# A change to a kernel

A Trainium2 kernel in raw Bass. Each change is traced through the code before it is run; then its result is given, and at the end why.

## The inputs

From the reference program:

~~~python
D_MODEL = 1024
BATCH = 1
SEQ = 512
DEPTH = 2
PLE_DIM = 256
HEAD_DIM = 64
CHUNK = 128
A_HEADS = 4
A_WIDTH = A_HEADS * HEAD_DIM
B_HEADS = 6
B_WIDTH = B_HEADS * HEAD_DIM
RET_THETA = 10000.0
C_HEADS = 6
C_KV_HEADS = 2
C_GROUP = C_HEADS // C_KV_HEADS
C_WIDTH = C_HEADS * HEAD_DIM
C_KV_WIDTH = C_KV_HEADS * HEAD_DIM
WINDOW = 128
ROPE_THETA = 500000.0
ROPE_DIM = HEAD_DIM // 4
MIX_WIDTH = A_WIDTH + B_WIDTH + C_WIDTH
IN_SIZES = (A_WIDTH, A_WIDTH, B_WIDTH, B_WIDTH, B_WIDTH, B_WIDTH, C_WIDTH, C_KV_WIDTH, C_KV_WIDTH)
IN_WIDTH = 2 * A_WIDTH + 4 * B_WIDTH + C_WIDTH + 2 * C_KV_WIDTH
D_FF = ((8 * D_MODEL + 3 * 256 - 1) // (3 * 256)) * 256
EPS = 1e-6
NEG_INF = -1e30
kernel_name = 'hymba_style_gmlp_retention_swa_hybrid'
_drawn_inputs = setup_inputs
def setup_inputs(seed: int = 0) -> dict:
    key = jax.random.key(seed)
    ks = jax.random.split(key, 19)
    f32 = jnp.float32
    def nrm(k, shape, scale):
        return jax.random.normal(k, shape, f32) * scale
    def gain(k, shape):
        return 1.0 + 0.1 * jax.random.normal(k, shape, f32)
    return {
        'x': nrm(ks[0], (BATCH, SEQ, D_MODEL), 1.0),
        'p': nrm(ks[1], (DEPTH, BATCH, SEQ, PLE_DIM), 1.0),
        'norm_mix_pre': gain(ks[2], (DEPTH, D_MODEL)),
        'w_in': nrm(ks[3], (DEPTH, D_MODEL, IN_WIDTH), D_MODEL ** -0.5),
        'gmlp_ln_w': gain(ks[4], (DEPTH, A_WIDTH)),
        'gmlp_ln_b': nrm(ks[5], (DEPTH, A_WIDTH), 0.02),
        'gmlp_ws': nrm(ks[6], (DEPTH, A_HEADS, CHUNK, CHUNK), CHUNK ** -0.5),
        'gmlp_bs': 1.0 + nrm(ks[7], (DEPTH, A_HEADS, CHUNK), 0.1),
        'ret_gn_w': gain(ks[8], (DEPTH, B_WIDTH)),
        'attn_sinks': nrm(ks[9], (DEPTH, C_HEADS), 0.5),
        'w_out': nrm(ks[10], (DEPTH, MIX_WIDTH, D_MODEL), MIX_WIDTH ** -0.5),
        'norm_mix_post': gain(ks[11], (DEPTH, D_MODEL)),
        'norm_ffn_pre': gain(ks[12], (DEPTH, D_MODEL)),
        'w_ffn_in': nrm(ks[13], (DEPTH, D_MODEL, 2 * D_FF), D_MODEL ** -0.5),
        'w_ffn_out': nrm(ks[14], (DEPTH, D_FF, D_MODEL), D_FF ** -0.5),
        'norm_ffn_post': gain(ks[15], (DEPTH, D_MODEL)),
        'w_ple_gate': nrm(ks[16], (DEPTH, D_MODEL, D_MODEL), D_MODEL ** -0.5),
        'w_ple_proj': nrm(ks[17], (DEPTH, PLE_DIM, D_MODEL), PLE_DIM ** -0.5),
        'ple_norm': gain(ks[18], (DEPTH, D_MODEL)),
    }
def setup_inputs(seed=0):
    import zlib
    import numpy as np
    out = dict(_drawn_inputs(seed))
    spreads = {}
    factors = {'gmlp_ln_b': 6.022, 'attn_sinks': 3.251}
    for name, (base, spread) in spreads.items():
        noise = np.random.default_rng([zlib.crc32(name.encode()), seed]).standard_normal(out[name].shape)
        drawn = base * np.exp(spread * noise) if base else spread * noise
        out[name] = jnp.asarray(drawn.astype(out[name].dtype))
    for name, factor in factors.items():
        out[name] = (out[name] * factor).astype(out[name].dtype)
    return out
~~~

## The kernel

This version passes the check below. Parts that the changes do not touch are left out, as marked.

~~~python
import numpy as np
import concourse.bass as bass
from concourse import mybir
F32 = mybir.dt.float32
F32R = mybir.dt.float32r
BF16 = mybir.dt.bfloat16
I32 = mybir.dt.int32
ALU = mybir.AluOpType
ACT = mybir.ActivationFunctionType
AX = mybir.AxisListType
P = 128
D = 1024
S = 512
TILES = S // P
KD = D // P
HD = 64
A_HEADS = 4
B_HEADS = 6
C_HEADS = 6
BW = B_HEADS * HD
AW = A_HEADS * HD
FF = 2816
FCH = FF // P
# ... lines 24 to 26 left out
SLOTS = 3
RAWS = 3
PIECE = 1024
GROUPS = {
    "ckv": (2 * AW + 5 * BW, 256),
    "cq": (2 * AW + 4 * BW, BW),
# ... lines 33 to 40 stand in the diff
    strips = []
    for g, (_, width) in GROUPS.items():
# ... lines 43 to 47 left out
    strips += [("ple", None, 0)]
    strips += [("gate", None, i) for i in range(4)]
    return strips
# ... lines 51 to 184 stand in the diff
def small_tables():
    f = np.float32
# ... lines 187 to 211 left out
def build_trunk(nc, depth, x_in, p_t, pre_mix, w_in, ln_w, ln_b, ws_t, bs_t, gn_w, sinks, w_out,
# ... lines 213 to 216 left out
    def place(name, shape, dt, kb):
        return nc.alloc_sbuf_tensor_at(name, shape, dt, offset=BASE + int(kb * KB))
# ... lines 219 to 222 left out
    mid_lo = place("mid_lo", [P, FCH, S], F32R, 92)
    raw = [place(f"raw{i}", [P, PIECE], F32, 136 + 4 * i) for i in range(RAWS)]
    w_hi = [place(f"w_hi{i}", [P, 2 * PIECE], F32R, 148 + 8 * i) for i in range(SLOTS)]
# ... lines 226 to 233 stand in the diff
    silu_g = place("silu_g", [P, S], F32, 205.75)
    y_hi = place("y_hi", [P, KD, S], F32R, 48)
    y_lo = place("y_lo", [P, KD, S], F32R, 64)
    bg = place("bg", [P, TILES, BW], F32, 80)
    bv = place("bv", [P, TILES, BW], F32, 86)
    bk = place("bk", [P, TILES, BW], F32, 92)
    bq = place("bq", [P, TILES, BW], F32, 98)
# ... lines 241 to 245 left out
    swa_y = [place(f"swa_y{i}", [P, C_HEADS, HD], F32, (110, 48)[i]) for i in range(2)]
    cq = [place(f"cq{i}", [P, BW], F32, 113 + 1.5 * i) for i in range(2)]
    ck = place("ck", [P, TILES, P], F32, 116)
# ... lines 249 to 263 stand in the diff
    xn = [place(f"xn{i}", [P, D], F32, 96 + 4 * i) for i in range(2)]
    junk = place("junk", [P, D], BF16, 104)
# ... lines 266 to 276 left out
    def small(n):
        a = tiny_at[0]
        tiny_at[0] += n
        return tiny[:, a:a + n]
# ... lines 281 to 289 left out
    half_neg = small(6)
# ... lines 291 to 293 left out
    lsum = [small(6) for _ in range(2)]
    esink = [small(6) for _ in range(2)]
    rl = [small(6) for _ in range(2)]
# ... lines 297 to 308 stand in the diff
        sems[name] = nc.alloc_semaphore(name)
        return sems[name]
# ... lines 311 to 313 left out
    consts_loaded = sem("consts_loaded")
# ... lines 315 to 334 left out
    evac_act = sem("evac_act")
# ... lines 336 to 342 left out
    swa_cur = sem("swa_cur")
    swa_S = sem("swa_S")
    swa_prev = sem("swa_prev")
    swa_m = sem("swa_m")
    swa_exp = sem("swa_exp")
    swa_PT = sem("swa_PT")
    swa_PTm = sem("swa_PTm")
    swa_o = sem("swa_o")
    swa_yr = sem("swa_yr")
    ret_T = sem("ret_T")
    ret_kqT = sem("ret_kqT")
    ret_sc = sem("ret_sc")
    ret_scm = sem("ret_scm")
    ret_o = sem("ret_o")
# ... lines 357 to 359 left out
    ret_v = sem("ret_v")
    ret_r = sem("ret_r")
    ret_yr = sem("ret_yr")
    y_T = sem("y_T")
# ... lines 364 to 366 left out
    gm_v = sem("gm_v")
    gm_r = sem("gm_r")
    gm_vn = sem("gm_vn")
# ... lines 370 to 376 left out
    p_lo_ready = sem("p_lo_ready")
    sig_ready = sem("sig_ready")
# ... lines 379 to 418 stand in the diff
    def evac(layer, gname, m):
        if gname in ACT_EVAC:
            return evac_act, layer * 4 * len(ACT_EVAC) + 4 * ACT_EVAC.index(gname) + m + 1
        return evac_dve, layer * 4 * len(DVE_EVAC) + 4 * DVE_EVAC.index(gname) + m + 1
    def pieces(g):
        layer, (kind, name, i) = g // NS, STRIPS[g % NS]
# ... lines 425 to 434 left out
    def piece_size(g):
        kind, name, _ = STRIPS[g % NS]
# ... lines 437 to 439 left out
    def ret_y_bank(c):
        return banks[7] if c < TILES - 1 else banks[5]
    with nc.Block() as block:
        @block.sync
        def _(sp):
# ... lines 445 to 489 left out
        def _(pe):
# ... lines 491 to 496 left out
            def mm_in(layer, g, strip, m):
                _, name, i = strip
# ... lines 499 to 532 left out
            def block_of(layer, strip, m):
                g = layer * NS + SIDX[strip]
                kind, _, i = strip
                pe.wait_ge(lo_ready, 2 * (g + 1))
                if kind == "in":
                    last = mm_in(layer, g, strip, m)
# ... lines 539 to 545 stand in the diff
                    if m == 3:
                        need = ("gmlp_yT",)
                    pe.wait_ge(y_lo_ready, y_count(layer, need))
                    last = mm_rows(y_hi, y_lo, 2 * i, g, m, i == 3, i == 0)
                elif kind == "ffn":
                    if m is not None:
                        pe.wait_ge(h_lo_ready, t_count(layer, "ffn", max(2 * m + 1, i)))
                    else:
                        if i >= 4:
                            pe.wait_ge(mid_lo_ready, layer * FCH + i - 3)
                        else:
                            pe.wait_ge(h_lo_ready, t_count(layer, "ffn", 3))
                    last = mm_ffn(layer, g, strip, m)
                elif kind == "fo":
                    if i == 0:
                        last_in_pair = max(j for j in range(FCH) if j % 4 == m)
                        pe.wait_ge(mid_lo_ready, layer * FCH + last_in_pair + 1)
                    pe.wait_ge(mid_lo_ready, layer * FCH + 2 * i + 2)
                    last = mm_rows(mid_hi, mid_lo, 2 * i, g, m, i == 0, i == FCH // 2 - 1)
                elif kind == "ple":
                    pe.wait_ge(h_lo_ready, t_count(layer, "gate", m))
# ... lines 567 to 573 left out
            def transposes(layer, stage, m):
                if stage == "gate":
                    pe.wait_ge(x_new, x_count(layer, "ffn", m))
                    src = x[:, m, :]
                else:
                    n = pre_count(layer, stage, m)
                    pe.wait_ge(xn_ready, n)
                    src = xn[(n - 1) % 2][:, :]
                for half in range(2):
                    for k in range(4):
                        kk = 4 * half + k
                        last = pe.transpose(banks[2 * m + half][:, k * P:(k + 1) * P],
                                            src[:, kk * P:(kk + 1) * P], T_("ident"))
                    last.then_inc(x_T, 1)
# ... lines 588 to 603 stand in the diff
                        pe.wait_ge(cq_roped, layer * TILES + c + 1)
                        if c:
# ... lines 606 to 611 left out
                    elif kind in ("swa_cur", "swa_prev"):
# ... lines 613 to 616 left out
                        if kind == "swa_cur":
                            pe.wait_ge(swa_cT, layer * TILES + TILES)
                            if c >= 2:
                                pe.wait_ge(y_lo_ready, y_count(layer, ("swa_yT", c - 2)))
# ... lines 621 to 627 left out
                        last.then_inc(swa_cur if kind == "swa_cur" else swa_prev, 1)
# ... lines 629 to 668 left out
                    elif kind == "ret_sc":
# ... lines 670 to 676 left out
                        last.then_inc(ret_sc, 1)
                    elif kind == "ret_o":
                        c = e[1]
                        pe.wait_ge(ret_scm, layer * TILES + c + 1)
                        if c == 0:
                            pe.wait_ge(evac_act, evac(layer, "bv", 3)[1])
# ... lines 683 to 692 left out
                        last.then_inc(ret_o, 1)
# ... lines 694 to 699 left out
                    elif kind == "ret_yT":
                        c = e[1]
                        pe.wait_ge(ret_yr, layer * TILES + c + 1)
                        if c == 0:
                            pe.wait_ge(y_lo_ready, y_count(layer, ("swa_yT", 3)))
# ... lines 705 to 711 stand in the diff
                        pe.wait_ge(gm_vn, layer * TILES + TILES)
                        pe.wait_ge(ws_ready, layer + 1)
                        pe.wait_ge(y_lo_ready, y_count(layer, ("ret_yT", 2)))
# ... lines 715 to 721 left out
                    elif kind == "gmlp_yT":
                        pe.wait_ge(gm_ya, layer + 1)
                        for k in range(2):
# ... lines 725 to 727 left out
                            last.then_inc(y_T, 1)
        @block.scalar
        def _(act):
            def y_split(layer, e, bank, dst):
                n = y_count(layer, e)
                act.wait_ge(y_T, n)
                act.activation(dst, bank, ACT.Copy).then_inc(y_hi_ready, 1)
            def conv(g):
                if g >= depth * NS:
                    return
                n = piece_size(g)
                if g >= SLOTS:
                    act.wait_ge(mm_done, used_count(g - SLOTS))
                for j in range(2):
                    q = 2 * g + j
                    act.wait_ge(raw_loaded[q % RAWS], 16 * (q // RAWS + 1))
                    act.activation(w_hi[g % SLOTS][:, j * n:(j + 1) * n], raw[q % RAWS][:, 0:n],
                                   ACT.Copy).then_inc(hi_ready, 1)
# ... lines 746 to 751 left out
            def pre(layer, stage, m):
                n = pre_count(layer, stage, m)
                if layer == 0 and stage == "mix":
                    act.wait_ge(x_loaded[m], 16)
                elif stage == "mix":
                    act.wait_ge(x_new, x_count(layer - 1, "gate", m))
                else:
                    act.wait_ge(x_new, x_count(layer, "mix", m))
                if n > 2:
                    act.wait_ge(pre_r, n - 2)
                after_squares()
                squares[0] += 1
                act.activation(junk[:], x[:, m, :], ACT.Square, scale=D ** -0.5,
                               accum_out=ss_pre[n % 2]).then_inc(pre_sq, 1)
            def split_T(layer, stage, m):
                for half in range(2):
                    dst = h_hi[:, 4 * half:4 * half + 4, m * P:(m + 1) * P]
                    if stage == "gate":
                        act.wait_ge(x_T, t_count(layer, stage, m, half))
                        src = banks[2 * m + half][:, :].rearrange("p (k t) -> p k t", k=4)
                    else:
# ... lines 773 to 795 stand in the diff
                        strip = {"mix": ("out", None, 0), "ffn": ("fo", None, FCH // 2 - 1),
                                 "ple": ("ple", None, 0)}[stage]
                        act.wait_ge(mm_done, mm_count(layer, strip, m))
# ... lines 799 to 805 left out
                                       accum_out=ss_post[n % 2][:, 1:2]).then_inc(post_sq, 1)
                        if stage == "ffn" and m == 0:
# ... lines 808 to 818 stand in the diff
                        if m or layer:
                            act.wait_ge(x_new, x_count(layer, "gate", m) - 1)
                        act.activation(sig[:, 0:512], banks[2 * m][:, :], ACT.Sigmoid)
                        act.activation(sig[:, 512:D], banks[2 * m + 1][:, :], ACT.Sigmoid).then_inc(sig_ready, 1)
                    elif kind == "mid":
                        j = e[1]
                        act.wait_ge(mm_done, mm_count(layer, ("ffn", None, j), 1 if j < 3 else None))
                        if j or layer:
                            act.wait_ge(prod_ready, layer * FCH + j)
                        if j == 0:
                            act.wait_ge(gm_vn, (layer + 1) * TILES)
                        act.activation(silu_g[:], banks[2 * (j % 4)][:, :], ACT.Silu).then_inc(silu_ready, 1)
                        act.wait_ge(prod_ready, layer * FCH + j + 1)
# ... lines 832 to 839 left out
                    elif kind == "swa_cur":
                        c = e[1]
                        act.wait_ge(swa_cur, layer * TILES + c + 1)
                        if c >= 2:
                            act.wait_ge(y_T, y_count(layer, ("swa_yT", c - 2)))
# ... lines 845 to 878 left out
                    elif kind == "mm" and e[1][0] == "in":
                        _, strip, m = e
# ... lines 881 to 887 left out
                        elif name == "cq":
                            if m >= 2:
                                act.wait_ge(swa_T, layer * TILES + m - 1)
                            act.activation(cq[m % 2][:].rearrange("p (j g d) -> p g j d", j=3, g=2),
                                           banks[m][:, 0:BW].rearrange("p (g j d) -> p g j d", j=3, g=2),
                                           ACT.Copy, scale=HD ** -0.5).then_inc(evac_act, 1)
                        elif name == "bv":
                            act.activation(bv[:, m, :], banks[m][:, 0:BW], ACT.Copy).then_inc(evac_act, 1)
                        elif name == "bg":
                            act.activation(bg[:, m, :], banks[m][:, 0:BW], ACT.Silu).then_inc(evac_act, 1)
                        else:
                            if m == 0:
                                act.wait_ge(swa_prev, (layer + 1) * 3)
                            act.activation(uv[:, m, :], banks[m][:, :], ACT.Gelu_apprx_tanh).then_inc(evac_act, 1)
        @block.gpsimd
        def _(pool):
            steps = [0]
            def step(ins):
                steps[0] += 1
                ins.then_inc(pool_step, 1)
                pool.wait_ge(pool_step, steps[0])
            pool.memset(half_neg, -0.5).then_inc(pool_init, 1)
            pool.memset(neg_big, NEG).then_inc(pool_init, 1)
            pool.wait_ge(pool_init, 2)
            def pre(layer, stage, m):
                n = pre_count(layer, stage, m)
                pool.wait_ge(pre_sq, n)
                if n > 2:
                    pool.wait_ge(xn_ready, n - 2)
                if n > 1:
# ... lines 918 to 927 stand in the diff
                        pool.wait_ge(post_sq, 2 * n)
                        if n > 2:
                            pool.wait_ge(*post_used(n - 2))
                        if n > 1:
                            pool.wait_ge(post_r, n - 1)
                        step(pool.tensor_scalar(t_post, ss_post[n % 2][:, 0:1], ss_post[n % 2][:, 1:2], EPS,
# ... lines 934 to 943 stand in the diff
                                           pattern=[[0, A_HEADS], [1, P]],
                                           channel_multiplier=-1).then_inc(ws_ready, 1)
                    elif kind == "ret_o":
                        n = layer * TILES + e[1] + 1
                        pool.wait_ge(ret_v, n)
# ... lines 949 to 962 stand in the diff
            def done(ins, signal):
                counts[signal.name] = counts.get(signal.name, 0) + 1
                ins.then_inc(signal, 1)
                dve.wait_ge(signal, counts[signal.name])
            def step(ins):
                done(ins, dve_step)
            def heads(ap, n):
                return ap.rearrange("p (h d) -> p h d", h=n)
            def conv(g):
                if g >= depth * NS:
                    return
                n = piece_size(g)
                for j in range(2):
                    q = 2 * g + j
                    dve.wait_ge(hi_ready, q + 1)
                    done(dve.tensor_tensor(w_lo[g % SLOTS][:, j * n:(j + 1) * n], raw[q % RAWS][:, 0:n],
                                      w_hi[g % SLOTS][:, j * n:(j + 1) * n].bitcast(F32),
                                      ALU.subtract), lo_ready)
            def pre(layer, stage, m):
                n = pre_count(layer, stage, m)
                dve.wait_ge(pre_r, n)
                if n > 2:
                    q = n - 3
                    lay, r = divmod(q, 2 * TILES)
                    dve.wait_ge(x_T, t_count(lay, "ffn" if r >= TILES else "mix", r % TILES))
                done(dve.tensor_scalar(xn[(n - 1) % 2][:], x[:, m, :], r_pre[n % 2], None,
                                  ALU.mult), xn_ready)
# ... lines 990 to 1016 left out
            def y_split(layer, e, bank, hi, lo):
                dve.wait_ge(y_hi_ready, y_count(layer, e))
# ... lines 1019 to 1022 left out
            def split_T(layer, stage, m):
                for half in range(2):
                    bank = banks[2 * m + half][:, :].rearrange("p (k t) -> p k t", k=4)
                    if stage != "gate":
                        dve.wait_ge(x_T, t_count(layer, stage, m, half))
                        w = prew[:, 0 if stage == "mix" else 1, layer, 4 * half:4 * half + 4]
                        done(dve.tensor_tensor(hT[half][:], bank, w[:, :, None].to_broadcast([P, 4, P]),
                                               ALU.mult), hT_ready)
                for half in range(2):
                    bank = banks[2 * m + half][:, :].rearrange("p (k t) -> p k t", k=4)
                    hi = h_hi[:, 4 * half:4 * half + 4, m * P:(m + 1) * P]
                    lo = h_lo[:, 4 * half:4 * half + 4, m * P:(m + 1) * P]
# ... lines 1035 to 1059 stand in the diff
                        if stage == "ple":
                            dve.wait_ge(ple_w_loaded, 16 * (layer + 1))
                        else:
                            dve.wait_ge(post_w_loaded, 16 * (2 * layer + (1 if stage == "mix" else 2)))
# ... lines 1064 to 1076 left out
                        if stage == "ffn" and m == 0:
                            dve.wait_ge(p_hi_ready, layer + 1)
# ... lines 1079 to 1088 stand in the diff
                        dve.wait_ge(ple_ready, layer * TILES + m + 1)
                        step(dve.tensor_tensor(sig[:], sig[:], ple_n[:, m, :], ALU.mult))
                        done(dve.tensor_tensor(x[:, m, :], x[:, m, :], sig[:], ALU.add), x_new)
                    elif kind == "mid":
                        j = e[1]
                        b = 2 * (j % 4) + 1
                        dve.wait_ge(silu_ready, layer * FCH + j + 1)
                        done(dve.tensor_tensor(banks[b][:, :], silu_g[:], banks[b][:, :], ALU.mult), prod_ready)
                        dve.wait_ge(mid_hi_ready, layer * FCH + j + 1)
                        done(dve.tensor_tensor(mid_lo[:, j, :], banks[b][:, :], mid_hi[:, j, :].bitcast(F32),
                                          ALU.subtract), mid_lo_ready)
                    elif kind == "swa_prev":
                        c = e[1]
# ... lines 1102 to 1107 stand in the diff
                        for g in range(2):
                            old = (swa_bank(c, g)[:, 0:BW].rearrange("p (h t) -> p h t", h=3) if c
# ... lines 1110 to 1116 left out
                    elif kind == "swa_PT":
                        c = e[1]
                        dve.wait_ge(swa_PT, layer * TILES + c + 1)
# ... lines 1120 to 1126 left out
                    elif kind == "swa_o":
# ... lines 1128 to 1132 left out
                        dve.wait_ge(swa_o, layer * TILES + c + 1)
# ... lines 1134 to 1139 left out
                    elif kind == "ret_sc":
                        c = e[1]
                        dve.wait_ge(ret_sc, layer * TILES + c + 1)
# ... lines 1143 to 1147 left out
                    elif kind == "ret_o":
                        c = e[1]
                        if c == 0:
                            step(dve.memset(state[:], 0.0))
                        dve.wait_ge(ret_o, layer * TILES + c + 1)
# ... lines 1153 to 1162 stand in the diff
                            for g in range(2):
                                r, q = slice(HD * g, HD * (g + 1)), slice(HD * g, HD * (g + 1))
# ... lines 1165 to 1169 left out
                            done(last, ret_state)
                    elif kind == "ret_norm":
# ... lines 1172 to 1186 stand in the diff
                            mixed = banks[6 + b][:, :].rearrange("p (c h d) -> p c h d", c=2, h=A_HEADS)
                            bias = bs[:, None, :, None].to_broadcast([P, 2, A_HEADS, HD])
# ... lines 1189 to 1198 left out
                    elif kind == "mm" and e[1][0] == "in":
                        _, strip, m = e
# ... lines 1201 to 1203 left out
                        if name == "ckv":
                            dve.wait_ge(evac_act, evac(layer, name, m)[1])
                            rope_part(ck[:, m, :], 2, m, ck_roped)
                        elif name == "cq":
                            dve.wait_ge(evac_act, evac(layer, name, m)[1])
                            rope_part(cq[m % 2][:], 6, m, cq_roped)
                        elif name in DVE_EVAC:
                            dve.wait_ge(mm_done, mm_count(layer, strip, m))
                            rope_full(layer, DVE_EVAC.index(name), m)
                        elif name == "bg":
                            dve.wait_ge(evac_act, evac(layer, name, m)[1])
# ... lines 1215 to 1235 stand in the diff
def kernel(x, p, norm_mix_pre, w_in, gmlp_ln_w, gmlp_ln_b, gmlp_ws, gmlp_bs, ret_gn_w, attn_sinks,
           w_out, norm_mix_post, norm_ffn_pre, w_ffn_in, w_ffn_out, norm_ffn_post, w_ple_gate,
# ... lines 1238 to 1240 left out
    depth = w_in.shape[0]
# ... lines 1242 to 1257 left out
    for name in _ORDER:
        a = np.ascontiguousarray(values[name])
        arrays[f"in_{name}"] = a
        args.append(nc.dram_tensor(f"in_{name}", a.shape, mybir.dt.from_np(a.dtype), kind="ExternalInput").ap())
# ... lines 1262 to 1265 left out
~~~

## The check

Each version is built for the chip and then run in the instruction-level simulator with its race detector on. The run must end, and the outputs must be finite and agree with the reference within bounds. A version can fail by a data race, a semaphore race, a deadlock, NaN or inf, wrong values, a read of memory that it has not written, or a refusal by the build. The simulator fills memory that was never written with NaN and refuses most reads of bytes that still belong to an earlier tile.

## Change 1, to the kernel above

~~~diff
--- before.py
+++ after.py
@@ -33,8 +33,8 @@
     "bk": (2 * AW + BW, BW),
     "bq": (2 * AW, BW),
     "bv": (2 * AW + 2 * BW, BW),
+    "a": (0, 2 * AW),
     "bg": (2 * AW + 3 * BW, BW),
-    "a": (0, 2 * AW),
 }
 GNAMES = list(GROUPS)
 def plan_strips():
@@ -51,134 +51,149 @@
 STRIPS = plan_strips()
 NS = len(STRIPS)
 SIDX = {s: i for i, s in enumerate(STRIPS)}
-def plan_schedule():
-    ev = []
-    done = set()
-    def mm(strip, m):
-        ev.append(("mm", strip, m))
-    def close(strip):
-        ev.append(("conv", SIDX[strip] + SLOTS))
-        done.add(strip)
+def plan_mixers():
     at = {}
     def put(u, *e):
         at.setdefault(u, []).append(e)
     for c in range(TILES):
         put(9 + c, "swa_T", c)
-        u = 13 + 6 * c
-        put(u, "swa_cur", c)
-        put(u + 1, "swa_prev", c)
-        put(u + 6, "swa_PT", c)
-        put(u + 8, "swa_o", c)
-        put(u + 10, "swa_yT", c)
+        u = 13 + 5 * c
+        for step, name in ((0, "swa_cur"), (1, "swa_prev"), (5, "swa_PT"), (7, "swa_o"), (9, "swa_yT")):
+            put(u + step, name, c)
+        u = 34 + 4 * c
+        for step, name in ((0, "ret_T"), (2, "ret_sc"), (3, "ret_o")):
+            put(u + step, name, c)
+        put(41 + 4 * (c // 4) + c, "gmlp_v", c)
+        put(42 + 4 * (c // 4) + c, "gmlp_n", c)
     for c in range(TILES):
-        u = 37 + 4 * c
-        put(u, "ret_T", c)
-        put(u + 2, "ret_sc", c)
-        put(u + 3, "ret_o", c)
-        put(u + 5, "ret_norm", c)
-        if c < TILES - 1:
-            put(u + 7, "ret_yT", c)
-    at[40 + 12].insert(0, at[40 + 12].pop())
-    for c in range(TILES - 2):
-        at[44 + 4 * c].sort(key=lambda e: e[0] == "ret_o")
-    put(55, "ret_yT", 3)
-    ins = [s for s in STRIPS if s[0] == "in"]
-    for m in (0, 1):
-        mm(ins[0], m)
-    ev.append(("T", "mix", 2))
-    mm(ins[0], 2)
-    ev.append(("T", "mix", 3))
-    mm(ins[0], 3)
-    close(ins[0])
-    u = 4
-    for s in ins[1:]:
-        for m in range(TILES):
-            mm(s, m)
-            for e in at.pop(u, ()):
-                ev.append(e)
-            u += 1
-        close(s)
-    o = [s for s in STRIPS if s[0] == "out"]
-    mm(o[0], 0)
-    ev += at.pop(52)
-    ev.append(("gmlp_mix",))
-    mm(o[0], 1)
-    ev += at.pop(54)
-    mm(o[1], 0)
-    ev += at.pop(55)
-    ev.append(("gmlp_yT",))
-    assert not at
-    mm(o[1], 1)
-    mm(o[0], 2)
-    mm(o[0], 3)
-    close(o[0])
-    mm(o[1], 2)
-    mm(o[1], 3)
-    close(o[1])
-    def tail(pair, stage, pre):
+        put(49 + c, "ret_norm", c)
+        put((50, 51, 52, 53)[c], "ret_yT", c)
+    return at
+def plan_schedule(depth):
+    ev = []
+    strips = {kind: [s for s in STRIPS if s[0] == kind] for kind, _, _ in STRIPS}
+    ins, o, f, fo, g = (strips[kind] for kind in ("in", "out", "ffn", "fo", "gate"))
+    ple = ("ple", None, 0)
+    layer = 0
+    def add(*e, lay=None):
+        ev.append((layer if lay is None else lay, e))
+    def mm(strip, m, lay=None):
+        add("mm", strip, m, lay=lay)
+    def close(strip):
+        add("conv", SIDX[strip] + SLOTS)
+    def tail(pair, renew, after):
+        lay = layer + (after == "mix")
         for m in range(TILES):
             mm(pair[0], m)
-            mm(pair[1], m)
+            if m >= 1:
+                add(*renew, m - 1)
+            if m >= 2 and lay < depth:
+                add("T", after, m - 2, lay=lay)
+            if m >= 1 and after != "gate" and lay < depth:
+                add("pre", after, m - 1, lay=lay)
             if m == TILES - 1:
                 close(pair[0])
-                close(pair[1])
-            if m >= 2:
-                ev.append(("T", pre, m - 2))
-            ev.append(("post", stage, m))
-            if pre == "ffn":
-                ev.append(("pre", pre, m))
-    tail(o[2:], "mix", "ffn")
-    f = [s for s in STRIPS if s[0] == "ffn"]
-    mm(f[0], 0)
-    ev.append(("T", "ffn", 2))
-    mm(f[1], 0)
-    ev.append(("T", "ffn", 3))
-    mm(f[2], 0)
-    for j in range(3):
-        mm(f[j], 1)
-        close(f[j])
-        ev.append(("mid", j))
-    for j in range(3, FCH):
-        mm(f[j], None)
-        close(f[j])
-        ev.append(("mid", j))
-    fo = [s for s in STRIPS if s[0] == "fo"]
-    for s in fo[:-2]:
-        for m in (2, 3, 0, 1):
-            mm(s, m)
-        close(s)
-    tail(fo[-2:], "ffn", "gate")
-    ple = ("ple", None, 0)
-    g = [s for s in STRIPS if s[0] == "gate"]
-    mm(ple, 0), ev.append(("post", "ple", 0))
-    mm(ple, 1), ev.append(("post", "ple", 1))
-    ev.append(("T", "gate", 2))
-    ev.append(("T", "gate", 3))
-    mm(ple, 2), ev.append(("post", "ple", 2))
-    mm(ple, 3)
-    close(ple)
-    ev.append(("post", "ple", 3))
-    for s in g[:2]:
-        for m in range(TILES):
-            mm(s, m)
-        close(s)
-    for m in range(TILES):
-        mm(g[2], m)
-        mm(g[3], m)
-        if m == TILES - 1:
-            close(g[2])
+            mm(pair[1], m)
+    for m, stage in ((0, "pre"), (1, "pre"), (0, "conv"), (0, "T"), (2, "pre"), (1, "T"), (3, "pre")):
+        add("conv", 0) if stage == "conv" else add(stage, "mix", m)
+    for layer in range(depth):
+        if layer == 0:
+            mm(ins[0], 0)
+            add("T", "mix", 2)
+            add("conv", 1)
+            mm(ins[0], 1)
+            mm(ins[0], 2)
+            add("T", "mix", 3)
+            add("conv", 2)
+            mm(ins[1], 0)
+            mm(ins[1], 1)
+            mm(ins[0], 3)
+            close(ins[0])
+        at = plan_mixers()
+        u = 4
+        for s in ins[1:]:
+            for m in range(TILES):
+                if u >= 6:
+                    mm(s, m)
+                for e in at.pop(u, ()):
+                    add(*e)
+                u += 1
+            close(s)
+        mm(o[0], 0)
+        for e in at.pop(52):
+            add(*e)
+        mm(o[1], 0)
+        for e in at.pop(53):
+            add(*e)
+        add("gmlp_mix")
+        mm(o[0], 1)
+        mm(o[1], 1)
+        add("gmlp_yT")
+        mm(o[0], 2)
+        mm(o[1], 2)
+        assert not at, at
+        mm(o[0], 3)
+        close(o[0])
+        mm(o[1], 3)
+        close(o[1])
+        tail(o[2:], ("post", "mix"), "ffn")
+        add("post", "mix", 3)
+        close(o[3])
+        mm(f[0], 0)
+        add("T", "ffn", 2)
+        add("pre", "ffn", 3)
+        mm(f[1], 0)
+        add("T", "ffn", 3)
+        mm(f[2], 0)
+        for j in range(3):
+            mm(f[j], 1)
+            close(f[j])
+            add("mid", j)
+        for j in range(3, FCH):
+            mm(f[j], None)
+            close(f[j])
+            add("mid", j)
+        for s in fo[:-2]:
+            for m in (2, 3, 0, 1):
+                mm(s, m)
+            close(s)
+        tail(fo[-2:], ("post", "ffn"), "gate")
+        add("post", "ffn", 3)
+        close(fo[-1])
+        mm(ple, 0)
+        add("T", "gate", 2)
+        mm(ple, 1)
+        add("post", "ple", 0)
+        add("T", "gate", 3)
+        mm(ple, 2)
+        add("post", "ple", 1)
+        mm(ple, 3)
+        close(ple)
+        add("post", "ple", 2)
+        add("post", "ple", 3)
+        for s in g[:2]:
+            for m in range(TILES):
+                mm(s, m)
+            close(s)
+        tail(g[2:], ("gated",), "mix")
+        nxt = layer + 1
+        if nxt < depth:
+            mm(ins[0], 0, nxt)
+            add("T", "mix", 2, lay=nxt)
+            add("gated", 3)
             close(g[3])
-        if m >= 2:
-            ev.append(("T", "next", m - 2))
-        ev.append(("gated", m))
-        ev.append(("pre", "mix", m))
+            mm(ins[0], 1, nxt)
+            mm(ins[0], 2, nxt)
+            add("pre", "mix", 3, lay=nxt)
+            mm(ins[1], 0, nxt)
+            mm(ins[1], 1, nxt)
+            add("T", "mix", 3, lay=nxt)
+            mm(ins[0], 3, nxt)
+            add("conv", SIDX[ins[0]] + SLOTS, lay=nxt)
+        else:
+            add("gated", 3)
     return ev
-SCHEDULE = plan_schedule()
-BLOCKS = [e[1:] for e in SCHEDULE if e[0] == "mm"]
-NB = len(BLOCKS)
-BIDX = {b: i for i, b in enumerate(BLOCKS)}
-STRIP_LAST = {s: max(i for i, b in enumerate(BLOCKS) if b[0] == s) for s in STRIPS}
-ACT_EVAC = ["ckv", "cq", "bv", "bg", "a"]
+ACT_EVAC = ["ckv", "cq", "bv", "a", "bg"]
 DVE_EVAC = ["bk", "bq"]
 POSTS = ["mix", "ffn", "ple"]
 TSTAGES = ["mix", "ffn", "gate"]
@@ -226,8 +241,8 @@
     w_lo = [place(f"w_lo{i}", [P, 2 * PIECE], F32R, 172 + 8 * i) for i in range(SLOTS)]
     post_w = place("post_w", [P, D], F32, 196)
     tab = place("tab", [P, TABLE_W], F32, 200)
-    later_m = place("later_m", [P, P], I32, 203)
-    tiny = place("tiny", [P, 192], F32, 203.5)
+    later_m = place("later_m", [P, P], I32, 202.84375)
+    tiny = place("tiny", [P, 232], F32, 203.34375)
     gnw = place("gnw", [P, BW], F32, 204.25)
     lnw = place("lnw", [P, AW], F32, 205.75)
     lnb = place("lnb", [P, AW], F32, 206.75)
@@ -249,15 +264,14 @@
     rope_x = place("rope_x", [P, BW], F32, 119)
     rope_a = place("rope_a", [P, BW], F32, 120.5)
     rope_b = place("rope_b", [P, BW], F32, 122)
-    ret_oc = place("ret_oc", [P, BW], F32, 119)
+    ret_oc = bq
+    ret_y = bk
     ret_sq = place("ret_sq", [P, BW], F32, 120.5)
-    ret_y = place("ret_y", [P, BW], F32, 122)
     cT = place("cT", [P, 4, S], F32, 123.5)
     uv = place("uv", [P, TILES, 2 * AW], F32, 123.5)
     cv = place("cv", [P, TILES, P], F32, 131.5)
     wsT = place("wsT", [P, A_HEADS, P], F32, 133.5)
     vn = place("vn", [P, TILES, AW], F32, 110)
-    vc = place("vc", [P, AW], F32, 114)
     vsq = place("vsq", [P, AW], F32, 115)
     state = place("state", [P, 3, P], F32, 196)
     upd = place("upd", [P, D], F32, 92)
@@ -297,12 +311,12 @@
     dsink = [small(6) for _ in range(2)]
     rmu = small(6)
     rvar = small(6)
-    rr = small(6)
+    rr = [small(6) for _ in range(TILES)]
     rvt = small(6)
     gmu = small(4)
     gvar = small(4)
     gvt = small(4)
-    gr = small(4)
+    gr = [small(4) for _ in range(2)]
     banks = [nc.alloc_psum_tensor(f"bank{i}", [P, 512], F32) for i in range(8)]
     sems = {}
     def sem(name):
@@ -379,40 +393,38 @@
     pool_step = sem("pool_step")
     pool_init = sem("pool_init")
     dve_step = sem("dve_step")
-    order_yT = [e for e in SCHEDULE if e[0] in ("swa_yT", "ret_yT", "gmlp_yT")]
-    NY = len(order_yT) + 1
+    schedule = plan_schedule(depth)
+    order_mm = {(layer, *e[1:]): i for i, (layer, e) in enumerate(
+        [entry for entry in schedule if entry[1][0] == "mm"])}
+    order_yT = []
+    for layer, e in schedule:
+        if e[0] in ("swa_yT", "ret_yT", "gmlp_yT"):
+            order_yT += [(layer, e)] * (2 if e[0] == "gmlp_yT" else 1)
     def y_count(layer, e):
-        i = order_yT.index(e)
-        return layer * NY + i + 1 + sum(f[0] == "gmlp_yT" for f in order_yT[:i + 1])
-    order_T = [("T", "mix", 0), ("T", "mix", 1)] + [e for e in SCHEDULE if e[0] == "T" and e[1] != "next"]
-    NT = 2 * len(order_T)
+        return len(order_yT) - order_yT[::-1].index((layer, e))
+    order_T = [(layer, *e[1:]) for layer, e in schedule if e[0] == "T"]
     def t_count(layer, stage, m, half=1):
-        return layer * NT + 2 * order_T.index(("T", stage, m)) + half + 1
-    order_hT = [e for e in order_T if e[1] != "gate"]
-    NHT = 2 * len(order_hT)
+        return 2 * order_T.index((layer, stage, m)) + half + 1
+    order_hT = [t for t in order_T if t[1] != "gate"]
     def hT_count(layer, stage, m, half):
-        return layer * NHT + 2 * order_hT.index(("T", stage, m)) + half + 1
-    order_post = [e for e in SCHEDULE if e[0] == "post"]
+        return 2 * order_hT.index((layer, stage, m)) + half + 1
+    order_post = [(layer, *e[1:]) for layer, e in schedule if e[0] == "post"]
     def post_count(layer, stage, m):
-        return layer * len(order_post) + order_post.index(("post", stage, m)) + 1
+        return order_post.index((layer, stage, m)) + 1
     def post_used(n):
-        layer, i = divmod(n - 1, len(order_post))
-        _, stage, m = order_post[i]
+        layer, stage, m = order_post[n - 1]
         if stage == "ple":
             return ple_ready, layer * TILES + m + 1
         return x_new, x_count(layer, stage, m)
-    def of_stage(layer, stage):
-        if stage != "next":
-            return layer, stage
-        return (layer + 1, "mix") if layer + 1 < depth else None
     def x_count(layer, stage, m):
         return layer * 3 * TILES + TSTAGES.index(stage) * TILES + m + 1
     def pre_count(layer, stage, m):
         return layer * 2 * TILES + (TILES if stage == "ffn" else 0) + m + 1
     def mm_count(layer, strip, m):
-        return layer * NB + BIDX[(strip, m)] + 1
+        return order_mm[(layer, strip, m)] + 1
     def used_count(g):
-        return (g // NS) * NB + STRIP_LAST[STRIPS[g % NS]] + 1
+        return 1 + max(i for (layer, strip, _), i in order_mm.items()
+                       if layer * NS + SIDX[strip] == g)
     def group_final(gname):
         n = 1 if GROUPS[gname][1] == 256 else 2
         return ("in", gname, n - 1)
@@ -539,7 +551,7 @@
                 elif kind == "out":
                     if i == 3:
                         if m < 2:
-                            pe.wait_ge(*evac(layer, "a", 2 * m + 1))
+                            pe.wait_ge(*evac(layer, GNAMES[-1], 2 * m + 1))
                         if m == 2:
                             pe.wait_ge(y_lo_ready, y_count(layer, ("ret_yT", 3)))
                     need = {2: ("ret_yT", m), 3: ("swa_yT", m), 1: ("ret_yT", m), 0: ("gmlp_yT",)}[i]
@@ -588,16 +600,12 @@
             def rows(g):
                 return slice(HD * g, HD * (g + 1))
             pe.wait_ge(table_loaded, 32)
-            transposes(0, "mix", 0)
-            transposes(0, "mix", 1)
-            for layer in range(depth):
-                for e in SCHEDULE:
+            for layer, e in schedule:
                     kind = e[0]
                     if kind == "mm":
                         block_of(layer, e[1], e[2])
                     elif kind == "T":
-                        if of_stage(layer, e[1]):
-                            transposes(*of_stage(layer, e[1]), e[2])
+                        transposes(layer, e[1], e[2])
                     elif kind == "swa_T":
                         c = e[1]
                         pe.wait_ge(ck_roped, layer * TILES + c + 1)
@@ -705,7 +713,7 @@
                         elif c < TILES - 1:
                             pe.wait_ge(y_lo_ready, y_count(layer, ("ret_yT", c - 1)))
                         for k in range(3):
-                            last = pe.transpose(ret_y_bank(c)[:, k * P:(k + 1) * P], ret_y[:, k * P:(k + 1) * P],
+                            last = pe.transpose(ret_y_bank(c)[:, k * P:(k + 1) * P], ret_y[:, c, k * P:(k + 1) * P],
                                                 T_("ident"))
                         last.then_inc(y_T, 1)
                     elif kind == "gmlp_mix":
@@ -773,23 +781,12 @@
                         act.wait_ge(hT_ready, hT_count(layer, stage, m, half))
                         src = hT[half][:]
                     act.activation(dst, src, ACT.Copy).then_inc(h_hi_ready, 1)
-            pre(0, "mix", 0)
-            pre(0, "mix", 1)
-            conv(0)
-            split_T(0, "mix", 0)
-            pre(0, "mix", 2)
-            split_T(0, "mix", 1)
-            pre(0, "mix", 3)
-            conv(1)
-            conv(2)
-            for layer in range(depth):
-                for e in SCHEDULE:
+            for layer, e in schedule:
                     kind = e[0]
                     if kind == "conv":
                         conv(layer * NS + e[1])
                     elif kind == "T":
-                        if of_stage(layer, e[1]):
-                            split_T(*of_stage(layer, e[1]), e[2])
+                        split_T(layer, e[1], e[2])
                     elif kind == "post":
                         _, stage, m = e
                         n = post_count(layer, stage, m)
@@ -808,11 +805,7 @@
                             act.wait_ge(p_loaded, 16 * (layer + 1))
                             act.activation(p_hi[:], p_raw[:], ACT.Copy).then_inc(p_hi_ready, 1)
                     elif kind == "pre":
-                        _, stage, m = e
-                        if stage == "ffn":
-                            pre(layer, "ffn", m)
-                        elif layer + 1 < depth:
-                            pre(layer + 1, "mix", m)
+                        pre(layer, e[1], e[2])
                     elif kind == "gated":
                         m = e[1]
                         act.wait_ge(mm_done, mm_count(layer, ("gate", None, 3), m))
@@ -918,10 +911,7 @@
                     pool.wait_ge(pre_r, n - 1)
                 step(pool.tensor_scalar(t_pre, ss_pre[n % 2], EPS, None, ALU.add))
                 pool.tensor_tensor(r_pre[n % 2], t_pre, half_neg[:, 0:1], ALU.pow).then_inc(pre_r, 1)
-            for m in range(TILES):
-                pre(0, "mix", m)
-            for layer in range(depth):
-                for e in SCHEDULE:
+            for layer, e in schedule:
                     kind = e[0]
                     if kind == "post":
                         n = post_count(layer, e[1], e[2])
@@ -934,10 +924,7 @@
                                                 ALU.add, ALU.add))
                         pool.tensor_tensor(r_post[n % 2], t_post, half_neg[:, 0:1], ALU.pow).then_inc(post_r, 1)
                     elif kind == "pre":
-                        if e[1] == "ffn":
-                            pre(layer, "ffn", e[2])
-                        elif layer + 1 < depth:
-                            pre(layer + 1, "mix", e[2])
+                        pre(layer, e[1], e[2])
                     elif kind == "swa_cur" and e[1] == 0:
                         pool.wait_ge(ws_loaded, 16 * (layer + 1))
                         pool.affine_select(out=wsT[:], in_=wsT[:], compare_op=ALU.is_ge, fill=0.0, base=0,
@@ -949,14 +936,16 @@
                         if n > 1:
                             pool.wait_ge(ret_r, n - 1)
                         step(pool.tensor_scalar(rvt, rvar, 1.0 / HD, EPS, ALU.mult, ALU.add))
-                        pool.tensor_tensor(rr, rvt, half_neg, ALU.pow).then_inc(ret_r, 1)
-                    elif kind == "mm" and e[1] == group_final("a"):
-                        n = layer * TILES + e[2] + 1
+                        pool.tensor_tensor(rr[e[1]], rvt, half_neg, ALU.pow).then_inc(ret_r, 1)
+                    elif kind == "gmlp_v":
+                        n = layer * TILES + e[1] + 1
                         pool.wait_ge(gm_v, n)
+                        if n > 2:
+                            pool.wait_ge(gm_vn, n - 2)
                         if n > 1:
                             pool.wait_ge(gm_r, n - 1)
                         step(pool.tensor_scalar(gvt, gvar, 1.0 / HD, EPS, ALU.mult, ALU.add))
-                        pool.tensor_tensor(gr, gvt, half_neg[:, 0:A_HEADS], ALU.pow).then_inc(gm_r, 1)
+                        pool.tensor_tensor(gr[e[1] % 2], gvt, half_neg[:, 0:A_HEADS], ALU.pow).then_inc(gm_r, 1)
         @block.vector
         def _(dve):
             counts = {}
@@ -1035,25 +1024,13 @@
                     src = bank if stage == "gate" else hT[half][:]
                     dve.wait_ge(h_hi_ready, t_count(layer, stage, m, half))
                     done(dve.tensor_tensor(lo, src, hi.bitcast(F32), ALU.subtract), h_lo_ready)
-            pre(0, "mix", 0)
-            pre(0, "mix", 1)
-            conv(0)
             dve.wait_ge(table_loaded, 32)
-            split_T(0, "mix", 0)
-            pre(0, "mix", 2)
-            split_T(0, "mix", 1)
-            pre(0, "mix", 3)
-            conv(1)
-            conv(2)
-            dve.wait_ge(consts_loaded, 32)
-            for layer in range(depth):
-                for e in SCHEDULE:
+            for layer, e in schedule:
                     kind = e[0]
                     if kind == "conv":
                         conv(layer * NS + e[1])
                     elif kind == "T":
-                        if of_stage(layer, e[1]):
-                            split_T(*of_stage(layer, e[1]), e[2])
+                        split_T(layer, e[1], e[2])
                     elif kind == "post":
                         _, stage, m = e
                         n = post_count(layer, stage, m)
@@ -1079,10 +1056,7 @@
                             done(dve.tensor_tensor(p_lo[:], p_raw[:], p_hi[:].bitcast(F32),
                                               ALU.subtract), p_lo_ready)
                     elif kind == "pre":
-                        if e[1] == "ffn":
-                            pre(layer, "ffn", e[2])
-                        elif layer + 1 < depth:
-                            pre(layer + 1, "mix", e[2])
+                        pre(layer, e[1], e[2])
                     elif kind == "gated":
                         m = e[1]
                         dve.wait_ge(sig_ready, layer * TILES + m + 1)
@@ -1102,6 +1076,7 @@
                         dve.wait_ge(swa_S, layer * TILES + c + 1)
                         if c == 0:
                             dve.wait_ge(params_loaded, 16 * 5 * (layer + 1))
+                            dve.wait_ge(consts_loaded, 32)
                         else:
                             dve.wait_ge(swa_prev, layer * 3 + c)
                         o = c % 2
@@ -1153,10 +1128,10 @@
                         o = heads(banks[4][:, 0:BW], 6)
                         step(dve.tensor_reduce(rmu, o, AX.X, ALU.add))
                         step(dve.tensor_scalar(rmu, rmu, 1.0 / HD, None, ALU.mult))
-                        done(dve.tensor_tensor(heads(ret_oc[:], 6), o, rmu[:, :, None].to_broadcast([P, 6, HD]),
+                        done(dve.tensor_tensor(heads(ret_oc[:, c, :], 6), o, rmu[:, :, None].to_broadcast([P, 6, HD]),
                                           ALU.subtract), ret_oread)
                         dve.wait_ge(ret_oread, layer * TILES + c + 1)
-                        step(dve.tensor_tensor(ret_sq[:], ret_oc[:], ret_oc[:], ALU.mult))
+                        step(dve.tensor_tensor(ret_sq[:], ret_oc[:, c, :], ret_oc[:, c, :], ALU.mult))
                         done(dve.tensor_reduce(rvar, heads(ret_sq[:], 6), AX.X, ALU.add), ret_v)
                         if c < TILES - 1:
                             dve.wait_ge(ret_kv, layer * 3 + c + 1)
@@ -1172,15 +1147,33 @@
                         c = e[1]
                         dve.wait_ge(gs_ready, layer * TILES + c + 1)
                         dve.wait_ge(ret_r, layer * TILES + c + 1)
-                        step(dve.tensor_tensor(heads(ret_oc[:], 6), heads(ret_oc[:], 6),
-                                               rr[:, :, None].to_broadcast([P, 6, HD]), ALU.mult))
-                        if c:
-                            dve.wait_ge(y_T, y_count(layer, ("ret_yT", c - 1)))
-                        done(dve.tensor_tensor(ret_y[:], ret_oc[:], bg[:, c, :], ALU.mult), ret_yr)
+                        oc = heads(ret_oc[:, c, :], 6)
+                        step(dve.tensor_tensor(oc, oc, rr[c][:, :, None].to_broadcast([P, 6, HD]), ALU.mult))
+                        done(dve.tensor_tensor(ret_y[:, c, :], ret_oc[:, c, :], bg[:, c, :], ALU.mult), ret_yr)
                     elif kind == "ret_yT":
                         c = e[1]
                         y_split(layer, e, ret_y_bank(c)[:, 0:BW].rearrange("p (k t) -> p k t", k=3),
                                 y_hi[:, 2:5, c * P:(c + 1) * P], y_lo[:, 2:5, c * P:(c + 1) * P])
+                    elif kind == "gmlp_v":
+                        m = e[1]
+                        dve.wait_ge(evac_act, evac(layer, "a", m)[1])
+                        v = heads(uv[:, m, AW:2 * AW], A_HEADS)
+                        step(dve.tensor_reduce(gmu, v, AX.X, ALU.add))
+                        step(dve.tensor_scalar(gmu, gmu, 1.0 / HD, None, ALU.mult))
+                        step(dve.tensor_tensor(heads(vn[:, m, :], A_HEADS), v,
+                                               gmu[:, :, None].to_broadcast([P, A_HEADS, HD]), ALU.subtract))
+                        step(dve.tensor_tensor(vsq[:], vn[:, m, :], vn[:, m, :], ALU.mult))
+                        if m or layer:
+                            dve.wait_ge(gm_r, layer * TILES + m)
+                        done(dve.tensor_reduce(gvar, heads(vsq[:], A_HEADS), AX.X, ALU.add), gm_v)
+                    elif kind == "gmlp_n":
+                        m = e[1]
+                        dve.wait_ge(gm_r, layer * TILES + m + 1)
+                        vch = heads(vn[:, m, :], A_HEADS)
+                        step(dve.tensor_tensor(vch, vch, gr[m % 2][:, :, None].to_broadcast([P, A_HEADS, HD]),
+                                               ALU.mult))
+                        step(dve.tensor_tensor(vn[:, m, :], vn[:, m, :], lnw[:], ALU.mult))
+                        done(dve.tensor_tensor(vn[:, m, :], vn[:, m, :], lnb[:], ALU.add), gm_vn)
                     elif kind == "gmlp_mix":
                         dve.wait_ge(gm_mix, layer + 1)
                         for b in range(2):
@@ -1215,21 +1208,6 @@
                             if m == 0:
                                 dve.wait_ge(params_loaded, 16 * 5 * (layer + 1))
                             done(dve.tensor_tensor(bg[:, m, :], bg[:, m, :], gnw[:], ALU.mult), gs_ready)
-                        elif name == "a":
-                            dve.wait_ge(evac_act, evac(layer, name, m)[1])
-                            v = heads(uv[:, m, AW:2 * AW], A_HEADS)
-                            vch = heads(vc[:], A_HEADS)
-                            step(dve.tensor_reduce(gmu, v, AX.X, ALU.add))
-                            step(dve.tensor_scalar(gmu, gmu, 1.0 / HD, None, ALU.mult))
-                            step(dve.tensor_tensor(vch, v, gmu[:, :, None].to_broadcast([P, A_HEADS, HD]),
-                                                   ALU.subtract))
-                            step(dve.tensor_tensor(vsq[:], vc[:], vc[:], ALU.mult))
-                            done(dve.tensor_reduce(gvar, heads(vsq[:], A_HEADS), AX.X, ALU.add), gm_v)
-                            dve.wait_ge(gm_r, layer * TILES + m + 1)
-                            step(dve.tensor_tensor(vch, vch, gr[:, :, None].to_broadcast([P, A_HEADS, HD]),
-                                                   ALU.mult))
-                            step(dve.tensor_tensor(vc[:], vc[:], lnw[:], ALU.mult))
-                            done(dve.tensor_tensor(vn[:, m, :], vc[:], lnb[:], ALU.add), gm_vn)
 _ORDER = ["x_in", "p_t", "pre_mix", "w_in", "ln_w", "ln_b", "ws_t", "bs_t", "gn_w", "sinks", "w_out",
           "post_mix", "pre_ffn", "w_ffn_in", "w_ffn_out", "post_ffn", "w_gate", "w_ple", "ple_norm",
           "table", "later"]
~~~

### Trace

1. Hunks in order.
- `GROUPS`: "a" moves before "bg", so the projection order is ckv, cq, bk, bq, bv, a, bg.
- `plan_mixers`/`plan_schedule(depth)`: one flat list of `(layer, e)`; new events `gmlp_v`, `gmlp_n`; `ret_norm` moves to units 49 to 52.
- Placement: `later_m` to 202.84375, `tiny` to 232 floats; `ret_oc = bq`, `ret_y = bk`; `vc` is removed.
- Small tiles: `rr` becomes four, `gr` two; `rvar`, `rvt`, `gvar`, `gvt`, `gmu` stay single.
- Count functions are rewritten over the flat schedule.
- PE: the out wait uses `GNAMES[-1]`; `ret_y[:, c, ...]` is transposed; prologue calls become schedule entries.
- ACT and Pool: prologues are removed; Pool gets `gmlp_v` with a `gm_vn` wait.
- DVE: prologue removed, `consts_loaded` moved to `swa_prev`; `ret_o`, `ret_norm` and the gMLP work are rewritten.

2. Space. `tiny` holds 232*4 = 928 bytes, from 203.34375 to 204.25 KiB, exactly where `gnw` begins. `later_m` takes 512 bytes from 202.84375 to 203.34375. The table now has 2912 bytes, 728 floats; `TABLE_W` is left out, so its fit cannot be shown. The added small tiles are 18 + 4 = 22 floats against 40 added, so `tiny` has room.

3. Prologue. The list begins pre 0, pre 1, conv 0, T 0, pre 2, T 1, pre 3, then `mm(ins[0], 0)`, T 2, conv 1. DVE pre 2 has n = 3 and q = 0, waiting for the transposes of mix 0, which precede it on PE. Pre 3 waits for mix 1, also earlier. Does a conv go missing? conv 0, 1, 2 are explicit and `close(ins[0])` gives 3; each later close follows strip order, so `q = 2 * g + j` rises without gaps.

4. Layer boundary and tails. With `after == "mix"`, `lay` is layer + 1. At m = 2 the order is `gated 1`, T mix 0, pre mix 1; pre mix 0 came at m = 1. Next layer's pre mix 2 has n = 11, q = 8, (layer 1, mix 0), already scheduled. The last layer adds no T or pre, since `lay < depth` fails. `close(g[1])` converts the next ins[0], and `close(g[2])` the next ins[1], before PE needs them. No cycle appears.

5. Units. ins[1:] starts at 4, so cq is 4-11, bk 12-19, bq 20-27, bv 28-35, a 36-43, bg 44-51; final strips evacuate a at 40-43 and bg at 48-51. `uv` covers `cT`; its first writer waits `swa_prev` for (layer + 1) * 3, and the last `swa_prev` is at 29. The out blocks wait for bg on banks 0 to 3, the last group, so `GNAMES[-1]` is right.

6. Does `ret_oc = bq` destroy an input? `bq[:, c]` is consumed by `ret_T` c, at 34 + 4c; `ret_o` c writes it three units later after `ret_o` from PE, which depends on the transposed operands. `ret_y[:, c]` overwrites bk at 49 + c, after DVE waited `ret_kv` for c below 3. Those slices are distinct per c, so the removed `y_T` wait in `ret_norm` guarded only the old single buffer.

7. `vn` at 110-114 covers `swa_y0` and part of `cq`. `gmlp_v` 0 is at 41; swa_yT 2 and 3 are at 32 and 37, and DVE's `y_split` waited on them through `y_hi_ready`. This closes.

8. Single `gvar`. DVE has "if m or layer: dve.wait_ge(gm_r, layer * TILES + m)" before rewriting `gvar`, so Pool has finished with the earlier value. `gr[m % 2]` is protected by Pool's "pool.wait_ge(gm_vn, n - 2)".

9. Single `rvar`. Does the same protection exist? DVE's `ret_o` ends "done(dve.tensor_reduce(rvar, heads(ret_sq[:], 6), AX.X, ALU.add), ret_v)". Pool waits `ret_v` for n, then reads it in "step(pool.tensor_scalar(rvt, rvar, 1.0 / HD, EPS, ALU.mult, ALU.add))" and signals `ret_r`. In the printed `ret_o` branch DVE waits `ret_o`, its own steps, `ret_oread`, and later `ret_kv`; never `ret_r`.

10. In the old schedule `ret_o` was at 40, 44, 48, 52 and `ret_norm` at 42, 46, 50, 54. `ret_norm` waits `ret_r` for c + 1, so each Pool read finished before the next write of `rvar`. The new `ret_o` units are 37, 41, 45, 49, with `ret_norm` at 49, 50, 51, 52. That ordering has gone between chunks.

11. Can another chain replace it? At 41 the entries were put in the order `gmlp_v` 0, then `ret_o` 1. In layer 0, `gmlp_v` 0 has m = 0 and no `gm_r` wait, so DVE reaches `ret_o` 1 with no wait on Pool's work after `ret_o` 0. In layer 1 that wait is for 4, an old count. PE's `ret_o` 1 waits `ret_scm`; Pool takes no printed part there. Thus the write of `rvar` for c = 1 is unordered with Pool's read for c = 0.

12. Later trips. Before `ret_o` 2 at 45, DVE's `gmlp_n` 1 waits `gm_r` 2, which Pool gives after its `ret_o` 1 work, so that pair is ordered. Before `ret_o` 3 at 49, Pool's `gmlp_v` 3 (44) came before its `ret_o` 2 work, and `ret_norm` 0 is appended after `ret_o` 3. So c = 3 is also unordered against the read for c = 2. The Trainium skill's big picture says engines are independent processors and unsynchronised access to one memory is a hazard; a write rarely arriving early does not order it. Lines 1143 to 1147 of `ret_sc` are left out; the printed lines show no `ret_r` wait there.

13. Weighing. Count functions, aliases and schedule order hold where printed; the table size is an unprinted space term. The `rvar` write against Pool's read, at chunk 1 of layer 0, lacks an ordering wait on every schedule. The forecast is a data race.

Verdict before the run: it fails with a data race (chance of passing: 10 in 100).

### Result

The version failed with a data race.

~~~text
RaceCondition: Single-core race (core 0)
WRITE(tiny_66) without proper synchronization with prior op READ(tiny_66) which is Pool instruction #17, but this WRITE is only synchronized with Pool instructions through #15.
Prior Instruction I-9125 :  PL TensorScalarPtr wait:S[ret_v]>=1 out=[dt.float32@tiny_66_set+169:[[232, 128], [1, 6]]] in=[dt.float32@tiny_66_set+139:[[232, 128], [1, 6]], 0.015625, 0.000001] op0=AluOpType.mult reverse0=False op1=AluOpType.add reverse1=False apply_transpose=False is_tensor_scalar_addr=False is_scalar_tensor_tensor=False is_tensor_tensor_scan=False negate_second_output=False  update:S[pool_step]++1
Current Instruction I-9905 : DVE TensorReduce wait:S[dve_step]>=85 out=[dt.float32@tiny_66_set+139:[[232, 128], [1, 6]]] in=[dt.float32@ret_sq_93_set:[[384, 128], [64, 6], [1, 64]]] op=AluOpType.add axis=AxisListType.X  update:S[ret_v]++1
~~~

## Trying a fix

Steps 9 to 11 found it. I-9125 is Pool's `rvar` read (+139) after `ret_v` 1, Pool #17; I-9905 is DVE's next `rvar` reduction, ordered only through #15. That write needs a `ret_r` wait for chunk c - 1; `gvar` already has its counterpart.

~~~diff
--- before.py
+++ after.py
@@ -1133,4 +1133,6 @@
                         dve.wait_ge(ret_oread, layer * TILES + c + 1)
                         step(dve.tensor_tensor(ret_sq[:], ret_oc[:, c, :], ret_oc[:, c, :], ALU.mult))
+                        if c:
+                            dve.wait_ge(ret_r, layer * TILES + c)
                         done(dve.tensor_reduce(rvar, heads(ret_sq[:], 6), AX.X, ALU.add), ret_v)
                         if c < TILES - 1:
~~~

Pool gives `ret_r` number layer * TILES + c after reading `rvar` for chunk c - 1, so every rewrite within a layer is ordered; for c = 0 of layer 1, `ret_norm` 3 already waited for 4. The next increment needs the following `ret_v`, so the count is safe and no cycle appears. The main risk is a second fault in left-out waits, such as reloads of `gnw` now that bg comes last. Chance of passing: 77 in 100.

The patched version passed the check.

The run confirms that the `ret_r` wait ends the race and brings no deadlock; the patched version was not run on a chip. The patch cures the fault and keeps the change's schedule, late `ret_norm` and tile splits. It gives up only the overlap of DVE's next `rvar` reduce with Pool's work on the previous chunk. The forecast's worry over `gnw` concerned left-out waits, and no fault showed there. The wait is one repair, not the only one: an `rvar` tile for each chunk, as `rr` has, would also keep the next reduce off the bytes that Pool reads; that was not tried.

## Why change 1 failed

The deciding rule is the message's: a write must be ordered after another engine's earlier read of the same bytes. The Trainium skill's big-picture page calls unsynchronised access by independent engines a real hazard. Before the change, `ret_norm` c waited for `ret_r` and stood ahead of the next `ret_o`, which ordered the two. On a chip a late Pool would take chunk 1's variance for chunk 0; not run.

The trace in hindsight. The forecast was right, and steps 9 to 11 decided it. Step 9's word "ends" is wrong, since for c below 3 the `ret_o` branch goes on after the reduce with the `ret_kv` wait and the work that signals `ret_state`. Recounted, the `ret_o` units 37, 41, 45, 49, the 928 bytes of `tiny` and the unit 41 order agree with the code. Step 12's second case, chunk 3 against chunk 2, was not shown by a run of its own; the wait in the patched version covers it too. Steps 6 and 7 rested partly on left-out lines (the operand reads of `ret_T`, the DVE branch of `swa_yT`), as did step 2 on `TABLE_W`; the patched version settles these in the simulator only. Step 9 also rested on left-out lines at the end of `ret_o`, and the wait that the repair adds supports it.

To carry over. When a change moves a consumer step later or splits some of its scratch tiles per chunk, check each scratch tile left single: find which wait ordered the other engine's read before the next write, and whether it still stands between them.
